# A change to a kernel

A Trainium2 kernel in raw Bass. Each change is traced through the code before it is run; then its result is given, and at the end why.

## The inputs

From the reference program:

~~~python
D_MODEL = 1024
BATCH = 1
SEQ = 256
DEPTH = 1
DEC_BATCH = 8
DEC_SEQ = 1
PAST_LEN = 2048
PAGE_SIZE = 128
N_BRANCH = 4
BR_WIDTH = D_MODEL // 2
N_GROUPS = 4
GROUP_CH = BR_WIDTH // N_GROUPS
CHUNK = 128
CONV_B_WIDTH = 3
POOL_WINDOWS = (2, 4, 8, 16)
POOL_STATE = max(POOL_WINDOWS) - 1
CONF_WIDTH = 31
N_EXPERTS = 64
TOP_K = 8
N_EXPERT_GROUPS = 8
TOPK_GROUPS = 4
D_EXPERT = D_MODEL // 4
D_SHARED = D_EXPERT
ROUTED_SCALE = 2.5
EPS = 1e-6
A_COLS = 2 * BR_WIDTH
B_COLS = 3 * BR_WIDTH
C_COLS = BR_WIDTH
D_COLS = 2 * BR_WIDTH
G_COLS = N_BRANCH * D_MODEL
IN_COLS = A_COLS + B_COLS + C_COLS + D_COLS + G_COLS
IN_SPLITS = (A_COLS, A_COLS + B_COLS, A_COLS + B_COLS + C_COLS, A_COLS + B_COLS + C_COLS + D_COLS)
kernel_name = "hybrid_gated_conv_pool_chunkmlp_moe_decoder_step"
~~~

The reference program's inputs, by name, type and shape:

~~~text
x_prompt: float32 [1, 256, 1024]
x_sample: float32 [8, 1, 1024]
state_conv: float32 [1, 8, 2, 512]
state_pool: float32 [1, 8, 15, 512]
state_conf: float32 [1, 8, 30, 512]
c_prompt: float32 [1, 1024]
c_sample: float32 [8, 1024]
ada_w: float32 [1, 1024, 6144]
ada_b: float32 [1, 6144]
norm1_g: float32 [1, 1024]
norm2_g: float32 [1, 1024]
w_in: float32 [1, 1024, 8192]
sgu_ln_g: float32 [1, 512]
sgu_ln_b: float32 [1, 512]
sgu_w: float32 [1, 4, 128, 128]
sgu_b: float32 [1, 4, 128]
conv_w: float32 [1, 3, 512]
pool_w: float32 [1, 4, 128, 128]
pool_scale: float32 [1, 512]
conf_w: float32 [1, 31, 512]
conf_b: float32 [1, 512]
conf_ln_g: float32 [1, 512]
conf_ln_b: float32 [1, 512]
w_branch: float32 [1, 4, 512, 1024]
w_out: float32 [1, 1024, 1024]
router_w: float32 [1, 1024, 64]
router_bias: float32 [1, 64]
e_gate: float32 [1, 64, 1024, 256]
e_up: float32 [1, 64, 1024, 256]
e_down: float32 [1, 64, 256, 1024]
s_gate: float32 [1, 1024, 256]
s_up: float32 [1, 1024, 256]
s_down: float32 [1, 256, 1024]
final_g: float32 [1024]
~~~

## The kernel

This version passes the check below. Parts that the changes do not touch are left out, as marked.

~~~python
from contextlib import ExitStack
import numpy as np
import concourse.bass as bass
from concourse import mybir
F32 = mybir.dt.float32
F32R = mybir.dt.float32r
I32 = mybir.dt.int32
ALU = mybir.AluOpType
ACT = mybir.ActivationFunctionType
AX = mybir.AxisListType
P = 128
D = 1024
KT = D // P
BR = D // 2
CT = BR // P
SEQ = 256
NS = 8
TOK = SEQ + NS
TILES = [(0, P), (P, P), (2 * P, NS)]
NC_ROWS = NS + 1
HC, HP, HF = 2, 15, 30
NE = 64
NG = 8
TOPG = 4
FE = D // 4
EPS = 1e-6
ROUTED_SCALE = 2.5
BLK = 512
UNIT = BLK // 2
ADA_TILE = 32
ADA_COLS = BLK // 4
RING = 4
NBANK = 8
R_CONFW, R_CONVW, R_CONFB, R_CLNG, R_CLNB, R_PSC, R_N1G = 0, 31, 34, 35, 36, 37, 38
NPROW = 40
BR_ORDER = (2, 1, 0, 3)
BLOCKS = ([("win", j) for j in (1, 7, 6, 3, 4, 5, 2, 0)]
          + [x for k in BR_ORDER for x in (("win", 8 + 2 * k), ("win", 9 + 2 * k), ("br", k))]
          + [("out", 0), ("out", 1)])
SPLIT = [(kind, j, h) for kind, j in BLOCKS for h in range(2)]
SPLIT_AT = {u: i for i, u in enumerate(SPLIT)}
# ... lines 42 to 48 stand in the diff
LIST_BANK = 7
def jobs_of_mixer():
    out = ["cT", ("ada", 0), ("ada", 1), ("modT", 0), ("ada", 2), ("modT", 1), "prow0", ("modT", 2)]
    out += [("hT", k) for k in range(KT)]
    out += [("ada", 3), ("modT", 3)]
    for kind, j in BLOCKS:
        if kind == "win" and j < 8:
            out += [("z", j, c) for c in range(CT)]
            if j == 7:
                out += ["wsT"] + [("hist", n) for n in range(4)] + [("vt", t) for t in range(3)]
            if j == 6:
                out.append("st_conf")
            if j == 4:
                out.append("st_conv")
            if j == 5:
                out.append("st_pool")
            if j == 0:
                out += [("sg", g) for g in range(CT)]
                out += [("pw", g) for g in range(CT)]
        elif kind == "win":
            k, half = (j - 8) // 2, (j - 8) % 2
            if half == 0 and k == BR_ORDER[3]:
                out.append("cmean")
            out += [("zg", k, 4 * half + c) for c in range(CT)]
            if half == 0:
                if k == BR_ORDER[3]:
                    out.append("cvar")
                out.append(("ada", 4 + 2 * BR_ORDER.index(k)))
        elif kind == "br":
            n = BR_ORDER.index(j)
            out += [("pr", j, d) for d in range(4)] + [("ada", 5 + 2 * n)] + [("pr", j, d) for d in range(4, KT)]
            if n < 3:
                out += [("bc", n, h) for h in range(2)]
    for t, j in MIX_JOBS:
        out.append(("mix", t, j))
        if (t, j) == (0, 1):
            out += [("h2T", 2, h) for h in range(2)]
        if (t, j) == (1, 1):
            out += [("h2T", 0, h) for h in range(2)]
    out += [("h2T", MIX_ORDER[-1], h) for h in range(2)]
    out += ["logit", ("bc", 3, 0), ("bc", 3, 1), ("shared_gate", 0), ("shared_up", 0), "slot", ("shared_gate", 1), ("shared_up", 1), "lists"]
    return out
JOBS = jobs_of_mixer()
JOB = {name: i for i, name in enumerate(JOBS)}
FIRST_BANK = (LIST_BANK - JOB["lists"]) % NBANK
def bank_of(name):
    return (JOB[name] + FIRST_BANK) % NBANK, JOB[name] // NBANK
def last_job(u, q):
    kind, j, h = u
    if kind == "br":
        return "pr", j, 4 * h + 2 * q + 1
    if kind == "out":
# ... lines 101 to 115 left out
def bass_decoder_step(nc, x_prompt, x_sample, state_conv, state_pool, state_conf, c_prompt, c_sample,
# ... lines 117 to 122 left out
    with ExitStack() as ctx:
# ... lines 124 to 131 left out
        def as_r(ap):
            return bass.AP(tensor=twins[ap.tensor.name], offset=ap.offset, ap=ap.ap)
# ... lines 134 to 136 left out
        wexp = sb_twin("wexp", [P, UNROLL, SLOTF])
# ... lines 138 to 266 left out
        names = """cnt_ready ld_c ya_ready v_stored sh_load ld_mod2 consts tables_zero x2_sq
                   sh_down_load h2_stored up_done down_done shared_done x_xt x_w even_load moe_done
                   fin_ready out_done pool_chain ld_stage wg_masked states_done w_hi w_lo h2_ready
# ... lines 270 to 276 left out
                   silu_ready x_silu fin_red fin_sq dve_chain ld_mod sg_used  xgt_act xgt_dve actT_ready sort_in sort_rank sort_turned sort_back sort_out job_ready order_ready ld_prow""".split()
        S = {n: sem(n) for n in names}
# ... lines 279 to 299 left out
        def unit_source(kind, j, h):
            if kind == "br":
                return w_branch[0, j, :, h * BLK:(h + 1) * BLK].rearrange("(k p) n -> p k n", p=P)
            w = {"win": w_in, "out": w_out}[kind]
# ... lines 304 to 307 left out
        def unit_view(u):
            return ring_room[:, SPLIT_AT[u] % RING, :].rearrange("p (k n) -> p k n", k=CT if u[0] == "br" else KT)
        def low(u, q):
            view = unit_view(u)
            n = view.shape[2] // 2
            return view[:, :, q * n:(q + 1) * n]
        def high_room(u):
            c = SPLIT_AT[u]
            spare = c - len(SPLIT) + 4
            return spare_hi[spare] if spare in (0, 1) else ring_room[:, RING + c % 2, :]
        def high(u, q):
            n = KT * UNIT // 2
            return high_room(u)[:, q * n:(q + 1) * n].rearrange("p (k n) -> p k n", k=CT if u[0] == "br" else KT)
        def await_unit(eng, u):
            i = SPLIT_AT[u]
# ... lines 323 to 342 left out
        def _(sp):
# ... lines 344 to 369 left out
            for i, u in enumerate(SPLIT):
                if i < RING:
                    await_full(sp, ("ada", i // 2))
                else:
                    await_full(sp, last_job(SPLIT[i - RING], 1))
# ... lines 375 to 460 left out
            for t, (t0, n) in enumerate(TILES):
                sp.wait_ge(S["fin_ready"], t + 1)
                dst = y_sample[:, 0, :] if t == 2 else y_prompt[0, t0:t0 + n, :]
                sp.dma_start(dst, x_sb[0:n, t, :]).then_inc(S["out_done"], 16)
            sp.wait_ge(S["out_done"], 3 * 16)
        @block.gpsimd
        def _(pool):
            n_chain = [0]
            def link(ins):
                n_chain[0] += 1
                ins.then_inc(S["pool_chain"], 1)
                pool.wait_ge(S["pool_chain"], n_chain[0])
            g = nc.gpsimd
            link(g.memset(ident[:], 0.0))
            g.affine_select(out=ident[:], in_=ident[:], compare_op=ALU.not_equal, fill=1.0, base=0,
                            pattern=[[-1, P]], channel_multiplier=1).then_inc(S["consts"], 1)
            g.memset(xn[:, 2, :], 0.0)
            g.memset(zeros[:], 0.0)
            g.memset(sel8[:], 0.0)
            g.memset(ones[:], 1.0)
            g.memset(cmean[:], 1.0 / BR)
            g.memset(lower[:], 1.0)
            g.memset(trig[:], 1.0)
            link(g.memset(valid[:], 1.0))
            g.affine_select(out=sel8[:], in_=sel8[:], compare_op=ALU.not_equal, fill=1.0, base=-NS,
                            pattern=[[0, P]], channel_multiplier=1)
            g.affine_select(out=lower[:], in_=lower[:], compare_op=ALU.is_ge, fill=0.0, base=-1,
                            pattern=[[1, P]], channel_multiplier=-1)
            g.affine_select(out=trig[:], in_=trig[:], compare_op=ALU.is_ge, fill=0.0, base=-1,
                            pattern=[[1, NG], [-1, NG]], channel_multiplier=0)
            g.affine_select(out=valid[:], in_=valid[:], compare_op=ALU.is_ge, fill=0.0, base=TOK - 1,
                            pattern=[[-P, 3]], channel_multiplier=-1)
            g.iota(iota_i[:], pattern=[[1, P]], base=0, channel_multiplier=0)
            g.iota(tokid_i[:], pattern=[[P, 3]], base=0, channel_multiplier=1)
            g.iota(expert_i, pattern=[[0, P]], base=0, channel_multiplier=1)
            g.iota(key_bias_i, pattern=[[-1, NE]], base=NE - 1, channel_multiplier=0)
            g.iota(rank_of_job_i[:, 0:2 * UNROLL], pattern=[[1, 2 * UNROLL]], base=0, channel_multiplier=0)
            g.iota(rank_of_job_i[:, 2 * UNROLL:], pattern=[[2, NE // UNROLL - 2], [1, 2], [LARGE - 2 * UNROLL, 2]],
                   base=2 * UNROLL, channel_multiplier=0)
            g.memset(to_job[:], 0.0)
            g.memset(gluP[:, :, 0:HF], 0.0)
            g.memset(zcP[:, :, 0:HP], 0.0)
            g.memset(cgP[:, :, 0:HC], 0.0)
            g.memset(st[:], 1.0)
# ... lines 505 to 510 stand in the diff
            with nc.allow_non_contiguous_dma(reason="history rows"):
# ... lines 512 to 517 stand in the diff
                g.dma_start(h_table[t0:t0 + n], xn[0:n, t, :]).then_inc(S["h2_stored"], 16)
            pool.wait_ge(S["h2_stored"], 3 * 16)
            pool.wait_ge(S["tables_zero"], 4 * 16)
            last_token = pool.alloc_register("last_token")
            pool.reg_mov(last_token, TOK - 1)
            def gather(i, j):
                e = UNROLL * i + j
                pool.wait_ge(S["lst_ready"], e + 1)
                need(pool, S["xt_done"], e - 3)
                pool.sem_inc(S["dma_may_go"], 1)
                n = rows_used(i, j)
                g.indirect_dma_start(out=xg[j][0:n], out_offset=None, in_=h_table,
                                     in_offset=bass.IndirectOffsetOnAxis(ap=idx[0:n, j, 0:1].bitcast(mybir.dt.uint32), axis=0),
                                     bounds_check=last_token, oob_is_err=False).then_inc(gathered[j], 16)
            def scatter(i, j):
                e = UNROLL * i + j
                pool.wait_ge(S["scatter_row_ready"], e + 1)
                need(pool, scattered[j % 2], 16 * (2 * i + j // 2))
                pool.wait_ge(S["ys_act"], e + 1)
                pool.wait_ge(S["ys_dve"], e + 1)
                pool.sem_inc(S["dma_may_go"], 1)
                n = rows_used(i, j)
                g.indirect_dma_start(out=(y_even, y_odd)[j % 2], out_offset=bass.IndirectOffsetOnAxis(ap=scatter_row[0:n, j, :].bitcast(mybir.dt.uint32), axis=0),
                                     in_=y_rows[0:n, j % 2, :], in_offset=None,
                                     bounds_check=last_token, oob_is_err=False, compute_op=ALU.add).then_inc(scattered[j % 2], 16)
            await_full(pool, ("h2T", MIX_ORDER[-1], 1))
            for j in range(UNROLL):
                gather(0, j)
            pool.wait_ge(S["x2_ready"], 6)
            g.dma_start(fing, final_g.rearrange("(a d) -> a d", a=1).to_broadcast([P, D])).then_inc(S["ld_fin"], 16)
            def body(i, first=False, last=False):
                for j in range(UNROLL):
                    if not (first and j == 0):
                        scatter(i if j else i - 1, (j - 1) % UNROLL)
                    if not last:
                        gather(i + 1, j)
            body(0, first=True)
            body(1)
            body(2)
            with pool.Fori(3, NE // UNROLL - 1) as i:
                body(i)
            body(NE // UNROLL - 1, last=True)
            scatter(NE // UNROLL - 1, UNROLL - 1)
            pool.wait_ge(scattered[0], 16 * (NE // 2))
            pool.wait_ge(scattered[1], 16 * (NE // 2))
# ... lines 563 to 585 left out
        def _(pe):
# ... lines 587 to 593 left out
            def parts(kind, j, h, q=None):
                u = kind, j, h
                pe.wait_ge(S["w_lo"], 2 * SPLIT_AT[u] + (2 if q is None else q + 1))
                if q is not None:
                    return as_r(high(u, q)), as_r(low(u, q))
                return (as_r(high_room(u).rearrange("p (q k n) -> p k q n", q=2, k=KT)),
                        as_r(unit_view(u).rearrange("p k (q n) -> p k q n", q=2)))
# ... lines 601 to 652 left out
            def columns(j, names):
                for c, name in enumerate(names):
                    w = parts("win", j, c // 2, c % 2)
                    out = claim(name)
                    for k in range(KT):
                        if (j, c) == (1, 0):
                            pe.wait_ge(S["h_split"], k + 1)
                        last = mm3(out[:, 0:TOK], [x[:, k, :] for x in w], [as_r(hT_hi[:, k, :]), as_r(hT[:, k, :])],
# ... lines 661 to 707 left out
            for n, k in enumerate(BR_ORDER):
# ... lines 709 to 724 left out
                for d in range(KT):
                    if d == CT:
                        ada(5 + 2 * n)
                    w = parts("br", k, d // 4, d // 2 % 2)
                    out = claim(("pr", k, d))
                    at = d % 2 * P
                    for c in range(CT):
                        last = mm3(out[:, 0:TOK], [x[:, c, at:at + P] for x in w], [as_r(y_hi[:, c, :]), as_r(ybr[:, k, c, :])],
# ... lines 733 to 747 left out
            for t, j in MIX_JOBS:
                t0, n = TILES[t]
                out = claim(("mix", t, j))
                for h in range(2):
                    w = parts("out", j, h)
                    for k in range(KT):
                        if (t, j, h) == (2, 0, 0):
                            pe.wait_ge(S["m_split"], k + 1)
                        last = mm3(out[0:n, h * UNIT:(h + 1) * UNIT].rearrange("p (q n) -> p q n", q=2), [as_r(m_hi[:, k, t0:t0 + n]), as_r(mT[:, k, t0:t0 + n])],
# ... lines 757 to 940 left out
        def _(ac):
# ... lines 942 to 968 left out
            def split_until(end):
                for m in range(n_split[0], min(end, 2 * len(SPLIT))):
                    u, q = SPLIT[m // 2], m % 2
# ... lines 972 to 979 left out
                    else:
                        held = SPLIT[m // 2 - (4 if u[0] == "out" else 2)]
                        await_full(ac, last_job(held, q))
                    F(as_r(high(u, q)), low(u, q), ACT.Copy).then_inc(S["w_hi"], 1)
                n_split[0] = max(n_split[0], end)
            def while_pe_on(kind, j, h, q):
                split_until(2 * SPLIT_AT[kind, j, h] + q + AHEAD)
            def h_high(k):
                ac.wait_ge(S["h_prompt"], k + 1)
                ac.wait_ge(S["h_ready"], k + 1)
                F(as_r(hT_hi[:, k, :]), hT[:, k, :], ACT.Copy).then_inc(S["h_hi"], 1)
# ... lines 991 to 1001 left out
            def z_out(j, func, dst, reader):
                for c in range(CT):
                    while_pe_on("win", j, c // 2, c % 2)
# ... lines 1005 to 1016 left out
            for c in range(CT):
                while_pe_on("win", 6, c // 2, c % 2)
                if c == 1:
                    ac.wait_ge(S["v_mean"], 1)
                    F(st[:, :, 6], st[:, :, 5], ACT.Sqrt, bias=epsc[:, 0:1]).then_inc(S["v_std"], 1)
            state_rows("st_conf", st_conf, HF, conf_p, conf_s)
            z_out(3, ACT.Copy, lambda c: tmpT[:, c, :], 6)
            for c in range(CT):
                while_pe_on("win", 4, c // 2, c % 2)
            state_rows("st_conv", st_conv, HC, conv_p, conv_s)
            ac.wait_ge(S["v_ready"], 1)
            ac.dma_start(chunk_v_s[0, :, 0, :], v_sb[0:NS, 2, :]).then_inc(S["v_stored"], 16)
            z_out(5, ACT.Copy, lambda c: zcP[:, c, HP:], None)
            for c in range(CT):
                while_pe_on("win", 2, c // 2, c % 2)
            state_rows("st_pool", st_pool, HP, pool_p, pool_s)
            z_out(0, ACT.Gelu, lambda c: tmpT[:, c, :], 4)
            def spread_out(i):
                for h in range(2):
                    b = await_full(ac, ("bc", i, h))
                    if i in (1, 3):
                        ac.wait_ge(S["st_stored"], 6 * 16)
                    free(F(bc[:, i, h * BLK:(h + 1) * BLK], b[:, :], ACT.Copy), ("bc", i, h))
            def split_y(n, k):
                if n == 0:
                    await_freed(ac, ("pw", CT - 1))
                else:
                    await_full(ac, ("pr", BR_ORDER[n - 1], KT - 1))
                if k == 1:
                    await_freed(ac, ("z", 2, CT - 1))
                elif k != 2:
                    ac.wait_ge(S["ya_ready" if k == 0 else "yd_ready"], CT)
                F(as_r(y_hi), ybr[:, k], ACT.Copy).then_inc(S["y_hi_ready"], 1)
            def merged_high(q):
                ac.wait_ge(S["mrg_ready"], q + 1)
                F(as_r(m_hi[:, 2 * q:2 * q + 2, :]), mT[:, 2 * q:2 * q + 2, :], ACT.Copy).then_inc(S["m_hi_ready"], 1)
            for n, k in enumerate(BR_ORDER):
                if n < 3:
                    split_y(n, k)
                else:
                    await_freed(ac, "cmean")
                    F(tmpT[:, :, :], dcv[:, :, :], ACT.Square).then_inc(S["sq_ready"], 1)
                if n:
                    spread_out(n - 1)
                for d in range(KT):
                    while_pe_on("win", 8 + 2 * k + d // 4, d // 2 % 2, d % 2)
# ... lines 1063 to 1068 stand in the diff
                        free(F(stat[:, 0, :], b[:, 0:TOK], ACT.Sqrt, bias=epsc[:, 0:1]), "cvar")
                    if n == 3 and d == 5:
                        ac.wait_ge(S["dn_ready"], 1)
                        for c in range(CT):
                            F(ybr[:, 3, c, :], dcv[:, c, :], ACT.Silu, scale=col(c, R_CLNG), bias=col(c, R_CLNB)).then_inc(S["yd_ready"], 1)
                        split_y(n, k)
                for q in range(4):
                    while_pe_on("br", k, q // 2, q % 2)
                    if n == 3 and q:
                        merged_high(q - 1)
            merged_high(3)
            split_until(2 * len(SPLIT))
            def h2_out(t):
                t0, n = TILES[t]
                for h in range(2):
                    b = await_full(ac, ("h2T", t, h))
                    free(F(hT[:, 4 * h:4 * h + 4, t0:t0 + n], b[:, 0:4 * n].rearrange("p (k c) -> p k c", k=4), ACT.Copy), ("h2T", t, h))
            for m, t in enumerate(MIX_ORDER):
                t0, n = TILES[t]
                ac.wait_ge(S["x2_ready"], X2_AT[t])
                link(F(squares[0:n, :], x_sb[0:n, t, :], ACT.Square, accum_out=st[0:n, t, 0:1]))
                F(st[0:n, t, 1:2], st[0:n, t, 0:1], ACT.Sqrt, scale=1.0 / D, bias=epsc[0:n, 0:1]).then_inc(S["x2_sq"], 1)
                if m:
                    h2_out(MIX_ORDER[m - 1])
            h2_out(MIX_ORDER[-1])
            b = await_full(ac, "logit")
            for t, (t0, n) in enumerate(TILES):
                last = F(sc[0:n, t, :], b[0:n, t * NE:(t + 1) * NE], ACT.Sigmoid)
            free(last, "logit")
            spread_out(3)
            for j in range(2):
                b = await_full(ac, ("shared_gate", j))
                free(F(sh_silu[:, j, :], b[:, 0:TOK], ACT.Silu), ("shared_gate", j))
            def rows_out(i, j):
                e = UNROLL * i + j
                n = rows_used(i, j)
                ac.wait_ge(S["xt_done"], e + 1)
                need(ac, S["up_done"], e - 1)
                F(xgT[j % 2][:, 0:4, 0:n], psum[:, 5, :].rearrange("p (k c) -> p k c", k=4)[:, :, 0:n], ACT.Copy).then_inc(S["xgt_act"], 1)
            def act_out(i, j):
                e = UNROLL * i + j
                n = rows_used(i, j)
                ac.wait_ge(S["tact_done"], e + 1)
                need(ac, S["down_done"], 2 * e - 2)
                F(actT[:, j % 2, :, 0:n], psum[:, 2, 0:2 * P].rearrange("p (h c) -> p h c", h=2)[:, :, 0:n], ACT.Copy).then_inc(S["actT_ready"], 1)
# ... lines 1114 to 1139 left out
            body(1)
            body(2)
            with ac.Fori(3, NE // UNROLL - 1) as i:
                body(i)
            body(NE // UNROLL - 1, last=True)
            act_out(NE // UNROLL - 1, UNROLL - 1)
            y_out(NE // UNROLL - 1, UNROLL - 1)
            def extra(r, e, n):
                ac.wait_ge(S["x_gu"], n + 1)
                F(silu[:, 0, :], psum[:, 0, 0:FE], ACT.Silu).then_inc(S["x_silu"], 1)
                ac.wait_ge(S["x_tact"], n + 1)
                F(actT[:, 0], psum[:, 2, 0:2 * P].rearrange("p (h c) -> p h c", h=2), ACT.Copy).then_inc(S["x_actT"], 1)
            F(sqrt_first[:], epsc[:], ACT.Sqrt)
            extra_passes(ac, extra)
            for t, (t0, n) in enumerate(TILES):
                if t == 2:
                    ac.wait_ge(S["fin_samples"], 1)
                else:
                    ac.wait_ge(S["fin_red"], t + 1)
                link(F(xn[0:n, t, :], x_sb[0:n, t, :], ACT.Square, accum_out=st[0:n, t, 0:1]))
                F(st[0:n, t, 1:2], st[0:n, t, 0:1], ACT.Sqrt, scale=1.0 / D, bias=epsc[0:n, 0:1]).then_inc(S["fin_sq"], 1)
        @block.vector
        def _(ve):
            n_chain = [0]
            V = nc.vector
            def mark(ins):
                n_chain[0] += 1
                ins.then_inc(S["dve_chain"], 1)
                return n_chain[0]
            def link(ins):
                ve.wait_ge(S["dve_chain"], mark(ins))
            ve.wait_ge(S["consts"], 2)
            V.tensor_copy(tokid[:], tokid_i[:])
            link(V.tensor_copy(iota_f[:], iota_i[:]))
            link(V.tensor_scalar(rc[:], iota_f[:, 0:16], 1.0, None, ALU.add))
            V.reciprocal(rc[:], rc[:])
            link(V.tensor_scalar(tokid[:], tokid[:], -BIG, None, ALU.add))
            V.tensor_copy(tab[:, :, :, 0], tokid[:].unsqueeze(2).to_broadcast([P, 3, NE]))
            V.tensor_copy(rank_of_job[:], rank_of_job_i)
            V.tensor_copy(key_bias[:], key_bias_i)
            V.tensor_copy(expert[:], expert_i)
            link(V.tensor_tensor(ident_two[:], ident[:, 0:NE], ident[:, NE:P], ALU.add))
            V.memset(expert[NE:P, :], 0.0)
            for e in range(FIXED):
                last = V.tensor_scalar(key_bias[:, e:e + 1], key_bias[:, e:e + 1], RANK_SCALE * (FIXED - e), None, ALU.add)
# ... lines 1185 to 1199 stand in the diff
                    at = (j if j < 4 else j - 4) * BLK + q * ADA_COLS
                    last = V.tensor_tensor(mod[:, at:at + ADA_COLS], b[q * ADA_TILE:q * ADA_TILE + NC_ROWS, 0:ADA_COLS], mod[:, at:at + ADA_COLS], ALU.add)
                free(last, ("ada", j))
            def shift_out(j):
                b = await_full(ve, ("modT", j))
                free(V.tensor_copy(S1[:, CT * j:CT * (j + 1), :].rearrange("p k r -> p (k r)"), b[:, 0:CT * NC_ROWS]), ("modT", j))
            def gain_out(j):
                b = await_full(ve, ("modT", j))
                gain = prm[:, :, R_N1G + j - 2:R_N1G + j - 1].to_broadcast([P, CT, NC_ROWS])
                ins = V.scalar_tensor_tensor(G1[:, CT * (j - 2):CT * (j - 1), :], b[:, 0:CT * NC_ROWS].rearrange("p (c r) -> p c r", c=CT), 1.0, gain,
                                             ALU.add, ALU.mult)
                free(ins, ("modT", j))
                await_freed(ve, ("modT", j))
                ve.sem_inc(S["g1_ready"], 1)
            def h_low(k):
                ve.wait_ge(S["h_hi"], k + 1)
                V.tensor_tensor(as_r(hT[:, k, :]), hT[:, k, :], as_r(hT_hi[:, k, :]).bitcast(F32), ALU.subtract).then_inc(S["h_split"], 1)
            def h_samples(k):
                ve.wait_ge(S["h_prompt"], k + 1)
                b = await_full(ve, ("hT", k))
                free(V.tensor_tensor(hT[:, k, SEQ:TOK], b[:, SEQ:TOK], G1[:, k, 0:NS], ALU.mult), ("hT", k))
                await_freed(ve, ("hT", k))
                V.tensor_tensor(hT[:, k, SEQ:TOK], hT[:, k, SEQ:TOK], S1[:, k, 0:NS], ALU.add).then_inc(S["h_ready"], 1)
            ve.wait_ge(S["ld_mod"], 16)
            ada_out(0)
            ada_out(1)
            shift_out(0)
            ve.wait_ge(S["x_sq"], 1)
            link(V.reciprocal(st[:, :, 2], st[:, :, 1]))
            for t, (t0, n) in enumerate(TILES):
                V.tensor_scalar(xn[0:n, t, :], x_sb[0:n, t, :], st[0:n, t, 2:3], None, ALU.mult).then_inc(S["x_norm"], 1)
            ada_out(2)
            shift_out(1)
            b = await_full(ve, "prow0")
            free(V.tensor_copy(prm[:].rearrange("p c r -> p (c r)"), b[:, 0:CT * NPROW]), "prow0")
            await_freed(ve, "prow0")
            gain_out(2)
            for k in range(CT):
                h_samples(k)
                if k:
                    h_low(k - 1)
# ... lines 1241 to 1247 stand in the diff
                    h_low(k - 1)
            h_low(KT - 1)
            def v_stats(t):
                n = TILES[t][1]
                b = await_full(ve, ("vt", t))
                link(V.bn_stats(bns[0:n, t, 0:6], b[0:n, :]))
                return V.bn_aggr(st[0:n, t, 4:6], bns[0:n, t, 0:6])
            def v_scaled(t):
                n = TILES[t][1]
                free(V.tensor_scalar(v_sb[0:n, t, :], psum[0:n, bank_of(("vt", t))[0], :], st[0:n, t, 4:5], st[0:n, t, 7:8], ALU.subtract, ALU.mult), ("vt", t))
            def v_affine(t, a, op):
                n = TILES[t][1]
                return V.tensor_tensor(v_sb[0:n, t, :], v_sb[0:n, t, :], lnv[0:n, a, :], op)
            def sample_conv(c):
                w = prm[:, c, R_CONFW:R_CONFW + HF].unsqueeze(1).to_broadcast([P, NS, HF])
                link(V.tensor_tensor(prod, confH[:, c, :, :], w, ALU.mult))
                link(V.tensor_reduce(dcv[:, c, SEQ:], prod, AX.X, ALU.add))
                link(V.scalar_tensor_tensor(dcv[:, c, SEQ:], gluP[:, c, HF + SEQ:], col(c, R_CONFW + HF), dcv[:, c, SEQ:], ALU.mult, ALU.add))
                mark(V.tensor_scalar(dcv[:, c, SEQ:], dcv[:, c, SEQ:], col(c, R_CONFB), None, ALU.add))
            short = [0] * CT
            def short_taps(h):
                for c in range(CT):
                    w = col(c, R_CONVW + h)
                    past = convH[:, c, :, h] if h < HC else cgP[:, c, HC + SEQ:]
                    if h == 0:
                        V.tensor_scalar(ybr[:, 1, c, 0:SEQ], cgP[:, c, 0:SEQ], w, None, ALU.mult)
                        short[c] = mark(V.tensor_scalar(ybr[:, 1, c, SEQ:], past, w, None, ALU.mult))
                    else:
                        ve.wait_ge(S["dve_chain"], short[c])
                        V.scalar_tensor_tensor(ybr[:, 1, c, 0:SEQ], cgP[:, c, h:h + SEQ], w, ybr[:, 1, c, 0:SEQ], ALU.mult, ALU.add)
                        short[c] = mark(V.scalar_tensor_tensor(ybr[:, 1, c, SEQ:], past, w, ybr[:, 1, c, SEQ:], ALU.mult, ALU.add))
            def pooled(c):
                win = 2 << c
                await_freed(ve, ("z", 5, c))
                src = zcP[:, c, :]
                for r in range(c + 1):
                    d = 1 << r
                    dst = sums[:, r % 2, :]
                    link(V.tensor_tensor(dst[:, 2 * d - 1:HP + SEQ], src[:, 2 * d - 1:HP + SEQ], src[:, d - 1:HP + SEQ - d], ALU.add))
                    src = dst
                own = zcP[:, c, HP:HP + SEQ]
                V.scalar_tensor_tensor(ybr[:, 2, c, win - 1:SEQ], src[:, HP + win - 1:HP + SEQ], 1.0 / win, own[:, win - 1:], ALU.mult, ALU.subtract)
                link(V.tensor_tensor(src[:, HP:HP + win - 1], src[:, HP:HP + win - 1], rc[:, 0:win - 1], ALU.mult))
                V.tensor_tensor(ybr[:, 2, c, 0:win - 1], src[:, HP:HP + win - 1], own[:, 0:win - 1], ALU.subtract)
                new = zcP[:, c, HP + SEQ:]
                part = prod[:, :, 0]
                if win > 2:
                    link(V.tensor_reduce(part, poolH[:, c, :, HP - win + 1:HP], AX.X, ALU.add))
                else:
                    link(V.tensor_copy(part, poolH[:, c, :, HP - 1]))
                link(V.tensor_tensor(part, part, new, ALU.add))
                V.scalar_tensor_tensor(ybr[:, 2, c, SEQ:], part, 1.0 / win, new, ALU.mult, ALU.subtract).then_inc(S["pooled_ready"], 1)
            taps = [0] * CT
            def conf_taps(h):
                for c in range(CT):
                    w = col(c, R_CONFW + h)
                    if h == 0:
                        taps[c] = mark(V.tensor_scalar(dcv[:, c, 0:SEQ], gluP[:, c, 0:SEQ], w, col(c, R_CONFB), ALU.mult, ALU.add))
# ... lines 1306 to 1319 stand in the diff
                                             (poolH.rearrange("p c s h -> p c (s h)"), NS * HP),
                                             (confH[:, :, 0:4, :].rearrange("p c s h -> p c (s h)"), 4 * HF),
                                             (confH[:, :, 4:8, :].rearrange("p c s h -> p c (s h)"), 4 * HF))):
                b = await_full(ve, ("hist", n))
                free(V.tensor_copy(dst, b[:, 0:CT * rows].rearrange("p (c r) -> p c r", c=CT)), ("hist", n))
            for t in range(3):
                last = v_stats(t)
            last.then_inc(S["v_mean"], 1)
            for c in range(CT):
# ... lines 1329 to 1342 stand in the diff
                    last = v_affine(c, 1, ALU.add)
                if c == 2:
                    last.then_inc(S["v_ready"], 1)
            await_freed(ve, ("z", 6, CT - 1))
            for c in range(CT):
# ... lines 1348 to 1369 stand in the diff
                b = await_full(ve, ("sg", c))
                V.tensor_tensor(ybr[:, 0, c, 0:SEQ].rearrange("p (t q) -> p t q", t=2), b[:, 0:SEQ].rearrange("p (t q) -> p t q", t=2),
                                sgub[:, c:c + 1, :].to_broadcast([P, 2, P]), ALU.add)
                free(V.tensor_scalar(ybr[:, 0, c, SEQ:], b[:, SEQ:TOK], sgub[:, c, 0:1], None, ALU.add), ("sg", c))
                await_freed(ve, ("sg", c))
                await_freed(ve, ("z", 0, c))
                V.tensor_tensor(ybr[:, 0, c, :], ybr[:, 0, c, :], tmpT[:, c, :], ALU.mult).then_inc(S["ya_ready"], 1)
            for c in range(CT):
                b = await_full(ve, ("pw", c))
                free(V.tensor_scalar(ybr[:, 2, c, :], b[:, 0:TOK], col(c, R_PSC), None, ALU.mult), ("pw", c))
            def merged_low(q):
                d = 2 * q
                ve.wait_ge(S["m_hi_ready"], q + 1)
                V.tensor_tensor(as_r(mT[:, d:d + 2, :]), mT[:, d:d + 2, :], as_r(m_hi[:, d:d + 2, :]).bitcast(F32), ALU.subtract).then_inc(S["m_split"], 2)
            next_tap = [0]
            def more_taps(n):
                for h in range(next_tap[0], next_tap[0] + n):
                    conf_taps(h)
                next_tap[0] += n
            for n, k in enumerate(BR_ORDER):
                if n == 3:
# ... lines 1391 to 1397 stand in the diff
                        await_freed(ve, "cvar")
                        link(V.reciprocal(stat[:, 1, :], stat[:, 0, :]))
                        V.tensor_tensor(dcv[:, :, :], dcv[:, :, :], stat[:, 1:2, :].to_broadcast([P, CT, TOK]), ALU.mult).then_inc(S["dn_ready"], 1)
                    if d == 3:
                        if n == 0:
                            ve.wait_ge(S["ld_mod2"], 16)
                        ada_out(4 + 2 * n)
                        if n in (1, 2):
                            more_taps(1)
                if n in (1, 2):
                    more_taps(1)
                if n == 2:
                    ve.wait_ge(S["dve_chain"], n_chain[0])
                    ve.sem_inc(S["dconv_ready"], 1)
                ve.wait_ge(S["y_hi_ready"], n + 1)
                V.tensor_tensor(as_r(ybr[:, k]), ybr[:, k], as_r(y_hi).bitcast(F32), ALU.subtract).then_inc(S["y_split"], 1)
                for d in range(KT):
                    b = await_full(ve, ("pr", k, d))
                    await_freed(ve, ("zg", k, d))
                    to = mT if n == 0 else sg
                    free(V.tensor_tensor(to[:, d, :], b[:, 0:TOK], sg[:, d, :], ALU.mult), ("pr", k, d))
                    if d == 3:
                        ada_out(5 + 2 * n)
                        if n == 2:
                            await_freed(ve, ("ada", 9))
                            V.scalar_tensor_tensor(mod[:, 2 * D:3 * D], mod[:, 2 * D:3 * D], 1.0, bc[0:NC_ROWS, 2, :], ALU.add, ALU.mult).then_inc(S["g2_rows"], 1)
                    if d % 2 == 0:
                        continue
                    if n:
# ... lines 1427 to 1433 stand in the diff
                        merged_low(d // 2 - 1)
                if 0 < n < 3:
# ... lines 1436 to 1442 stand in the diff
                t0, n = TILES[t]
                m = MIX_ORDER.index(t)
                b = await_full(ve, ("mix", t, j))
                a = slice(j * BLK, (j + 1) * BLK)
                free(V.tensor_tensor(xn[0:n, t, a], b[0:n, :], rows_of(0, t, n, a.start, a.stop), ALU.mult), ("mix", t, j))
                await_freed(ve, ("mix", t, j))
                V.tensor_tensor(x_sb[0:n, t, a], x_sb[0:n, t, a], xn[0:n, t, a], ALU.add).then_inc(S["x2_ready"], 1)
                if j == 0:
                    continue
                ve.wait_ge(S["x2_ready"], X2_AT[t])
                mark(V.tensor_tensor(xn[0:n, t, :], x_sb[0:n, t, :], rows_of(2, t, n, 0, D), ALU.mult))
                ve.wait_ge(S["x2_sq"], m + 1)
                link(V.reciprocal(st[0:n, t, 2:3], st[0:n, t, 1:2]))
                V.scalar_tensor_tensor(xn[0:n, t, :], xn[0:n, t, :], st[0:n, t, 2:3], rows_of(1, t, n, 0, D), ALU.mult, ALU.add).then_inc(S["h2_ready"], 1)
            await_freed(ve, "logit")
            link(V.tensor_tensor(bsd[:], sc[:], rtb[:].unsqueeze(1).to_broadcast([P, 3, NE]), ALU.add))
            for t in range(3):
                for q in range(NG):
                    last = V.max(gm[:, t, q, :], bsd[:, t, q * 8:(q + 1) * 8])
            link(last)
            link(V.tensor_tensor(gs[:], gm[:, :, :, 0], gm[:, :, :, 1], ALU.add))
            for t in range(3):
                mine = gs[:, t, :].unsqueeze(2).to_broadcast([P, NG, NG])
                other = gs[:, t, :].unsqueeze(1).to_broadcast([P, NG, NG])
                V.tensor_tensor(cmp_[:, t], other, mine, ALU.is_gt)
                last = V.tensor_tensor(cmp2[:, t], other, mine, ALU.is_equal)
            link(last)
            link(V.tensor_tensor(cmp2[:], cmp2[:], trig[:].unsqueeze(1).to_broadcast([P, 3, NG, NG]), ALU.mult))
            link(V.tensor_tensor(cmp_[:], cmp_[:], cmp2[:], ALU.add))
            link(V.tensor_reduce(gs[:], cmp_[:], AX.X, ALU.add))
            link(V.tensor_scalar(gs[:], gs[:], float(TOPG), None, ALU.is_lt))
            link(V.tensor_scalar(gm[:, :, :, 0], gs[:], -1.0, 1e30, ALU.add, ALU.mult))
            sel_g = gs[:].unsqueeze(3).to_broadcast([P, 3, NG, 8])
            pen_g = gm[:, :, :, 0:1].to_broadcast([P, 3, NG, 8])
            link(V.tensor_tensor(msk[:].rearrange("p t (g e) -> p t g e", g=NG), bsd[:].rearrange("p t (g e) -> p t g e", g=NG), sel_g, ALU.mult))
            link(V.tensor_tensor(msk[:].rearrange("p t (g e) -> p t g e", g=NG), msk[:].rearrange("p t (g e) -> p t g e", g=NG), pen_g, ALU.add))
            for t in range(3):
                last = V.max(gm[:, t, 0, :], msk[:, t, :])
            link(last)
            for t in range(3):
                last = V.match_replace(sel[:, t, :], gm[:, t, 0, :], msk[:, t, :], -3e30)
            link(last)
            link(V.tensor_tensor(sel[:], sel[:], msk[:], ALU.not_equal))
            V.tensor_tensor(sel[:], sel[:], valid[:].unsqueeze(2).to_broadcast([P, 3, NE]), ALU.mult).then_inc(S["sel_ready"], 1)
            ve.wait_ge(S["sel_ready"], 1)
# ... lines 1488 to 1617 left out
            def extra(r, e, n):
                for t in range(3):
                    last = V.tensor_scalar(oh[:, 0, t, :], iota_f[:], posm[:, t, bass.ds(e, 1)], float(-CAP * r), ALU.subtract, ALU.is_equal)
# ... lines 1621 to 1654 left out
def kernel(**inputs):
# ... lines 1656 to 1659 left out
    for name in _INS:
        a = np.ascontiguousarray(inputs[name])
        arrays[f"in_{name}"] = a
        args.append(nc.dram_tensor(f"in_{name}", a.shape, F32, kind="ExternalInput").ap())
    for i, shape in enumerate(_OUTS):
        args.append(nc.dram_tensor(f"out_{i}", shape, F32, kind="ExternalOutput").ap())
    args.append(nc.dram_tensor("h_table", (TOK, D), F32, kind="Internal").ap())
    args.append(nc.dram_tensor("y_even", (TOK, D), F32, kind="Internal").ap())
    args.append(nc.dram_tensor("y_odd", (TOK, D), F32, kind="Internal").ap())
# ... lines 1669 to 1671 left out
~~~

## The check

Each version is built for the chip and then run in the instruction-level simulator with its race detector on. The run must end, and the outputs must be finite and agree with the reference within bounds. A version can fail by a data race, a semaphore race, a deadlock, NaN or inf, wrong values, a read of memory that it has not written, or a refusal by the build. The simulator fills memory that was never written with NaN and refuses most reads of bytes that still belong to an earlier tile. The race detector takes semaphore waits and drains, with what follows from them, as order. Queue order serves between TensorE's matmuls and transposes, except in the row-tile case below; on another engine it does not order a compute instruction's write after an earlier compute instruction's read, whatever the distance. It also counts as data races, when nothing orders them, two engines on one PSUM bank and 32-partition quadrant, reads included; two matmuls from different row tiles of one tiling mode into one bank and quadrant; and two Pool instructions in which different Q7 cores both read or both write the same 16 partitions, the cores being counted from each operand's start partition. A wait on an engine's compute instruction covers its earlier compute instructions. Most reads of SBUF or PSUM bytes last written under another tensor's name are refused, padding included.

## Change 1, to the kernel above

~~~diff
--- before.py
+++ after.py
@@ -42,7 +42,6 @@
 FIRST_BRANCH = SPLIT_AT["win", 8 + 2 * BR_ORDER[0], 0]
 PER_BRANCH = 6
 AHEAD = 4
-BEHIND = 3
 MIX_JOBS = ((2, 0), (0, 0), (2, 1), (0, 1), (1, 0), (1, 1))
 MIX_ORDER = (2, 0, 1)
 X2_AT = {t: MIX_JOBS.index((t, 1)) + 1 for t in MIX_ORDER}
@@ -505,6 +504,13 @@
             g.memset(bns[:], 1.0)
             g.memset(epsc[:], EPS)
             g.memset(sc[:], 0.0).then_inc(S["consts"], 1)
+            def lows(a, b):
+                for m in range(a, b):
+                    u, q = SPLIT[m // 2], m % 2
+                    pool.wait_ge(S["w_hi"], m + 1)
+                    g.tensor_tensor(out=as_r(low(u, q)), in0=low(u, q), in1=as_r(high(u, q)).bitcast(F32),
+                                    op=ALU.subtract).then_inc(S["w_lo"], 1)
+            lows(0, 2 * CT)
             pool.wait_ge(S["ld_stage"], 5 * 16)
             g.affine_select(out=wsr, in_=wsr, compare_op=ALU.is_ge, fill=0.0, base=0,
                             pattern=[[0, CT], [-1, P]], channel_multiplier=1).then_inc(S["wg_masked"], 1)
@@ -512,6 +518,7 @@
                 g.dma_start(conv_s[0, :, 0:HC - 1, :], state_conv[0, :, 1:HC, :]).then_inc(S["states_done"], 16)
                 g.dma_start(pool_s[0, :, 0:HP - 1, :], state_pool[0, :, 1:HP, :]).then_inc(S["states_done"], 16)
                 g.dma_start(conf_s[0, :, 0:HF - 1, :], state_conf[0, :, 1:HF, :]).then_inc(S["states_done"], 16)
+            lows(2 * CT, 2 * len(SPLIT))
             for m, t in enumerate(MIX_ORDER):
                 t0, n = TILES[t]
                 pool.wait_ge(S["h2_ready"], m + 1)
@@ -1063,6 +1070,8 @@
                     b = await_full(ac, ("zg", k, d))
                     if n:
                         await_freed(ac, ("pr", BR_ORDER[n - 1], d))
+                    if n > 1:
+                        ac.wait_ge(S["sg_used"], CT * (n - 2) + d // 2 + 1)
                     free(F(sg[:, d, :], b[:, 0:TOK], ACT.Sigmoid), ("zg", k, d))
                     if n == 3 and d == 3:
                         b = await_full(ac, "cvar")
@@ -1185,15 +1194,6 @@
             link(last)
             b = await_full(ve, "cT")
             free(V.tensor_copy(cT[:].rearrange("p k r -> p (k r)"), b[:, 0:KT * NC_ROWS]), "cT")
-            n_low = [0]
-            def lows_until(end):
-                for m in range(n_low[0], min(end, 2 * len(SPLIT))):
-                    u, q = SPLIT[m // 2], m % 2
-                    ve.wait_ge(S["w_hi"], m + 1)
-                    V.tensor_tensor(as_r(low(u, q)), low(u, q), as_r(high(u, q)).bitcast(F32), ALU.subtract).then_inc(S["w_lo"], 1)
-                n_low[0] = max(n_low[0], end)
-            def while_pe_on(kind, j, h, q):
-                lows_until(2 * SPLIT_AT[kind, j, h] + q + BEHIND + 1)
             def ada_out(j):
                 b = await_full(ve, ("ada", j))
                 for q in range(4):
@@ -1241,7 +1241,6 @@
             h_low(CT - 1)
             ada_out(3)
             gain_out(3)
-            lows_until(1)
             for k in range(CT, KT):
                 h_samples(k)
                 if k > CT:
@@ -1306,14 +1305,10 @@
                     else:
                         ve.wait_ge(S["dve_chain"], taps[c])
                         taps[c] = mark(V.scalar_tensor_tensor(dcv[:, c, 0:SEQ], gluP[:, c, h:h + SEQ], w, dcv[:, c, 0:SEQ], ALU.mult, ALU.add))
-            for c in range(CT):
-                while_pe_on("win", 1, c // 2, c % 2)
             ve.wait_ge(S["ld_param"], NPARAM * 16)
             for c in range(CT):
                 last = V.tensor_scalar(wdiag[:, c, :], ident[0:NS, 0:NS], w00[:, c:c + 1], None, ALU.mult)
             last.then_inc(S["ws_ready"], 1)
-            for c in range(CT):
-                while_pe_on("win", 7, c // 2, c % 2)
             b = await_full(ve, "wsT")
             free(V.tensor_copy(wsT.rearrange("p g q -> p (g q)"), b[:, :]), "wsT")
             for n, (dst, rows) in enumerate(((convH.rearrange("p c s h -> p c (s h)"), NS * HC),
@@ -1329,14 +1324,12 @@
                 b = await_full(ve, ("z", 6, c))
                 await_freed(ve, ("z", 7, c))
                 free(V.tensor_tensor(gluP[:, c, HF:], b[:, 0:TOK], tmpT[:, c, :], ALU.mult), ("z", 6, c))
-                while_pe_on("win", 6, c // 2, c % 2)
                 if c == 2:
                     ve.wait_ge(S["v_std"], 1)
                     link(V.reciprocal(st[:, :, 7], st[:, :, 6]))
                     for t in range(3):
                         last = v_scaled(t)
             for c in range(CT):
-                while_pe_on("win", 3, c // 2, c % 2)
                 if c < 3:
                     await_freed(ve, ("vt", c))
                     link(v_affine(c, 0, ALU.mult))
@@ -1348,22 +1341,18 @@
                 b = await_full(ve, ("z", 4, c))
                 await_freed(ve, ("z", 3, c))
                 free(V.tensor_tensor(cgP[:, c, HC:], b[:, 0:TOK], tmpT[:, c, :], ALU.mult), ("z", 4, c))
-                while_pe_on("win", 4, c // 2, c % 2)
                 sample_conv(c)
             await_freed(ve, ("z", 4, CT - 1))
             for c in range(CT):
-                while_pe_on("win", 5, c // 2, c % 2)
                 if c <= HC:
                     short_taps(c)
             for c in range(CT):
                 b = await_full(ve, ("z", 2, c))
                 ve.wait_ge(S["dve_chain"], short[c])
                 free(V.tensor_tensor(ybr[:, 1, c, :], b[:, 0:TOK], ybr[:, 1, c, :], ALU.mult), ("z", 2, c))
-                while_pe_on("win", 2, c // 2, c % 2)
                 if c < 2:
                     pooled(c)
             for c in range(CT):
-                while_pe_on("win", 0, c // 2, c % 2)
                 if c < 2:
                     pooled(2 + c)
             for c in range(CT):
@@ -1391,7 +1380,6 @@
                     b = await_full(ve, "cmean")
                     free(V.tensor_tensor(dcv[:, :, :], dcv[:, :, :], b[:, 0:TOK].unsqueeze(1).to_broadcast([P, CT, TOK]), ALU.subtract), "cmean")
                 for d in range(KT):
-                    while_pe_on("win", 8 + 2 * k + d // 4, d // 2 % 2, d % 2)
                     if n < 3:
                         more_taps(1)
                     if n == 3 and d == 4:
@@ -1427,7 +1415,6 @@
                         await_freed(ve, ("pr", k, d))
                         ins = V.tensor_tensor(mT[:, d - 1:d + 1, :], mT[:, d - 1:d + 1, :], sg[:, d - 1:d + 1, :], ALU.add)
                         ins.then_inc(S["mrg_ready"] if n == 3 else S["sg_used"], 1)
-                    while_pe_on("br", k, d // 4, d // 2 % 2)
                     if n == 0 and d > 1:
                         more_taps(1)
                     if n == 3 and d > 1:
@@ -1436,7 +1423,6 @@
                     ve.wait_ge(S["sg_used"], n * KT // 2)
             assert next_tap[0] == HF + 1
             merged_low(3)
-            lows_until(2 * len(SPLIT))
             await_freed(ve, ("bc", 0, 1))
             await_freed(ve, ("bc", 2, 1))
             for t, j in MIX_JOBS:
~~~

### Trace

1. Hunks in order.
   - `BEHIND` goes.
   - Pool gains `lows(a, b)`: it waits `w_hi`, subtracts high from low in place in the ring and increments `w_lo`. It is called as `lows(0, 2 * CT)` before the `ld_stage` wait, and as `lows(2 * CT, 2 * len(SPLIT))` after the three state DMAs.
   - ScalarE gains a wait on `sg_used` before `sg[:, d, :]` is rewritten, for n > 1.
   - VectorE loses `lows_until`, its `while_pe_on` and every call of them, so it no longer touches `w_hi`, `w_lo` or the ring.

2. Does any use of the removed names remain? `BEHIND` was used only in the removed `while_pe_on`. ScalarE keeps its own `while_pe_on`, with `AHEAD = 4`. The removed calls cover hunks 1185, 1241, 1306, 1329, 1348, 1391, 1427 and 1436. No printed VectorE line still names them.

3. Counts. BLOCKS has 8 + 12 + 2 = 22 entries, so SPLIT has 44 units and 88 halves. Pool does m = 0..7, then 8..87, one `w_lo` each. PE waits `2 * SPLIT_AT[u] + (2 if q is None else q + 1)`:
   - the first unit, q = 0, needs 1;
   - unit 20, q = 1, needs 42;
   - unit 43, whole, needs 88.

   The order matches that of the old loop, and Pool is the only incrementer seen. Each count means the same half as before.

4. Operands. For `win`, low is [128, 8, 128] with row step 256, and high is [128, 8, 128] dense. For `br`, the ring unit is viewed as 4 × 512, low is [128, 4, 256], and high takes 1024 elements as 4 × 256. All are fp32 in SBUF starting at partition 0, so Pool's lack of a PSUM port does not matter. Each Q7 core serves its own 16 partitions. The output carries the fp32r type as on VectorE, and the subtraction is fp32. The Trainium skill does not say whether Pool refuses an fp32r output. Nothing printed makes it illegal, but it stays a small risk.

5. Who else touches the halves? ScalarE reads low and writes high, then increments `w_hi`; Pool waits `w_hi >= m + 1` before its in-place write, which orders it after that read. PE reads both after `w_lo`. Refill of a ring slot waits `await_full(sp, last_job(SPLIT[i - RING], 1))`, which follows PE, which follows `w_lo`. Rewrite of a high room waits `await_full(ac, last_job(held, q))` two units back, or four for `out`. Unit 42 uses room 0, last used by unit 38, which is four back. The spare rooms' waits for units 40 and 41 are left out. ScalarE and PE stand on both ends of each Pool access.

6. Deadlock at the front: can `lows(0, 8)` block something it needs? m = 0..7 are units 0..3, that is `win` 1 and `win` 7. ScalarE's m = 4 needs ("z", 1, 0), which needs `w_lo` 1; m = 7 needs ("z", 1, 3), which needs `w_lo` 4. None needs `wg_masked`. JOBS puts "wsT" after ("z", 7, 3), so PE needs `w_lo` 8 and then presumably the mask, which Pool produces next. Could the `ld_stage` loads need a later low? In the older code the mask was equally needed at that place in PE's order, before any `win` 6 product, so its loads cannot need halves of `win` 6. After the mask Pool issues three DMAs without waiting, then goes on with m = 8. That closes this cycle.

7. Later deadlock. A middle trip: m = 42 is unit 21, q = 0. ScalarE needs unit 19's first half finished by PE, which has `w_lo` 39 from Pool already. For the last, m = 87, Pool needs only `w_hi` 88. The `h2_ready` loop and the gathers begin after that, while `h2_ready` itself follows the mix jobs, which need all lows. Pool is at the right place, since ScalarE's `split_until(2 * len(SPLIT))` precedes its own `x2_ready` waits. VectorE lost waits only, which cannot add a cycle.

8. Which orders went with the removed VectorE work? The old `w_lo` put PE, and so ScalarE, behind earlier VectorE instructions. The plain victim is `sg`. For n = 1 and 2 VectorE does `mT += sg` on pairs and increments `sg_used`; `await_freed(ac, ("pr", ...))` covers only the product before that add. The new wait is `CT * (n - 2) + d // 2 + 1`. At n = 2, d = 0 gives 1, the n = 1 add of d 0 and 1; d = 7 gives 4. At n = 3, d = 0 gives 5 and d = 7 gives 8. Increments are 4 for n = 1 and 4 for n = 2; n = 3 goes to `mrg_ready`. At n = 1 there is no add to cover, as n = 0 writes `mT` directly and freed `pr` covers its read of `sg`. Every rewrite has its matching count.

9. Can that new wait hang? At n = 2, ScalarE's `split_y` has already waited for ("pr", BR_ORDER[1], 7); VectorE then finishes the n = 1 adds without anything later from ScalarE. At n = 3, ScalarE first does `await_freed(ac, "cmean")`, a VectorE instruction after all n = 2 adds and its `sg_used` wait of 8. It is met.

10. VectorE's own dependencies, now that waits between its instructions are gone:
   - `sample_conv` links each `prod` use, and `await_freed(ve, ("z", 6, CT - 1))` covers `confH` and `gluP`.
   - `short_taps` waits `short[c]`, after `await_freed(ve, ("z", 4, CT - 1))`.
   - Each `pooled` has links after the earlier reads of `sums`, and a later link passes before `part` is rewritten.
   - `conf_taps` waits `taps[c]`; the count 24 + 3 + 4 = 31 still meets the assert.
   - `mT` across branches is covered by `sg_used` at 4 and 8, and from n = 0 to n = 1 by `await_freed(ve, ("pr", k, d))`.

   Waits on `w_hi` never ordered VectorE against itself.

11. Other crossings that could have leaned on `w_lo` or `w_hi`.
   - `y_hi`: rewritten only after the last `pr` of the previous branch is full.
   - `tmpT` Square at n = 3: `split_y` for k = 0 waited `ya_ready` earlier on ScalarE.
   - `dcv` rescale: behind `cvar`, which follows `sq_ready`.
   - `v_std`: has its own semaphores both ways.
   - `mT` low: behind `m_hi_ready`.
   - `bc`: its reads wait freed ("bc", 0, 1) and ("bc", 2, 1).

   PE's waits for `v_sb`, state rows and `dconv_ready` are left out, and so is any sharing of room among `sg`, `mT` and `spare_hi`; they cannot be judged here.

12. Weighing. No printed line shows a fault. The riskiest new access is ScalarE's rewrite of `sg` once VectorE no longer holds PE back, closed by `ac.wait_ge(S["sg_used"], CT * (n - 2) + d // 2 + 1)`. Next comes Pool's in-place write of the ring, closed by `pool.wait_ge(S["w_hi"], m + 1)`. The remaining doubt is a hidden order through the old `w_lo`, which would appear as a data race. The forecast is a pass.

Verdict before the run: it passes the check (chance of passing: 71 in 100).

### Result

The version passed the check. It also gave the right result on a Trainium2 chip.

## Why change 1 passed

A near version failed with a data race:

~~~text
RaceCondition: Single-core race (core 0)
WRITE(wexp) without proper synchronization with prior op READ(wexp) which is DVE instruction #314, but this WRITE is only synchronized with DVE instructions through #313.
Prior Instruction I-6915 : DVE TensorTensor wait:S[bank_free0]>=14 out=[dt.float32@mT_set+1584:[[2112, 128], [1, 528]]] in=[dt.float32@mT_set+1584:[[2112, 128], [1, 528]], dt.float32@wexp_set+1584:[[24576, 128], [1, 528]]] op=AluOpType.add  update:S[sg_used]++1
[cut]
~~~

From that version to this one:

~~~diff
--- before.py
+++ after.py
@@ -1071,4 +1071,6 @@
                     if n:
                         await_freed(ac, ("pr", BR_ORDER[n - 1], d))
+                    if n > 1:
+                        ac.wait_ge(S["sg_used"], CT * (n - 2) + d // 2 + 1)
                     free(F(sg[:, d, :], b[:, 0:TOK], ACT.Sigmoid), ("zg", k, d))
                     if n == 3 and d == 3:
~~~

The weak place is the rewrite of `sg` by `free(F(sg[:, d, :], b[:, 0:TOK], ACT.Sigmoid), ("zg", k, d))`. VectorE reads `sg` in the product that frees ("pr", ...), and, for n > 0, again in the later `mT` add of a pair. `await_freed(ac, ("pr", BR_ORDER[n - 1], d))` covers the product only.

The near version lacks the `sg_used` wait. Its message names the add: 528 = 2 × 264 elements at +1584 = 6 × 264, the pair d = 6, 7, updating `sg_used`. The write is ordered only through #313, likely the d = 7 product; the message does not print the writer, likely this Sigmoid at n = 2. At n = 3 `await_freed(ac, "cmean")` already lies behind all adds. The earlier pairs' adds precede further products, so bank frees likely cover them; `claim` is left out.

Before the change VectorE produced `w_lo` for the next branch's later halves after that add, and PE waited for it before filling "zg". With the subtraction on Pool that order is gone. `ac.wait_ge(S["sg_used"], CT * (n - 2) + d // 2 + 1)` restores it: 4 at n = 2, d = 6 and 7. The rule, that one engine's write must be ordered after another engine's earlier read by semaphore waits or drains, with what follows from them, comes from the task's check and the message.

The trace in hindsight. Step 8 decided it: it found the uncovered add and counted the wait correctly, 1 to 4 and 5 to 8. Three side claims are false. Step 7, "VectorE lost waits only": it also lost the ring subtractions and the `w_lo` increments, now Pool's. Step 10, "Waits on `w_hi` never ordered VectorE against itself": ScalarE issues later splits after waits such as `await_freed(ac, ("pr", BR_ORDER[n - 1], d))`, so such a wait covered earlier VectorE work. Step 11, on `bc`, "its reads wait freed ("bc", 0, 1) and ("bc", 2, 1)": the `g2_rows` instruction reads `bc[0:NC_ROWS, 2, :]` at n = 2, before either of those waits. None of the three changes the outcome.

Step 6 guessed with "presumably" and leaned on the older code; steps 5 and 11 left the spare rooms and PE's waits open. The pass settles these for the checker, and settles step 4's doubt about Pool's fp32r output. The chip run shows right values there; no chip run of the near version is shown.

To carry over. When work that fed another engine's semaphore moves off an engine, look for that engine's other reads that the old increments also covered, here the add after the freed product, and check that each rewrite waits on a count which includes the last such read.
